# Hybrid transformer block with delta-rule recurrence, sparse attention and MLP

A Trainium2 kernel in Tile, and a series of changes to it. Each change is traced through the code, then its result is given.

The kernel projects 528 tokens (16 lead tokens and four chunks of 128) head by head on the Tensor engine, splitting each operand into `hi` and `lo` parts. `conv` applies a four-tap convolution and SiLU on the Vector and Scalar engines, and each head's follow-up work waits in the list `todo` until `later` traces it, mostly behind a matmul of a following head. Key products scaled by gate decays are inverted by substitution and block products, then drive a recurrence over the chunks. Indexed sparse attention, a gated merge, the output projection and an MLP built from block sums follow. Tiles rotate through tags with few slots; Tile derives the semaphores from accesses in trace order, and `issue_after` adds order on one engine.

## The inputs

The reference program's inputs, by name, type and shape:

~~~text
x: float32 [1, 512, 1024]
meta_tokens: float32 [16, 1024]
pre_mix_norm: float32 [1, 1024]
w_in: float32 [1, 1024, 8280]
conv_w: float32 [1, 4, 3072]
a_log: float32 [1, 8]
dt_bias: float32 [1, 8]
gdn_norm: float32 [1, 128]
w_branch_gdn: float32 [1, 1024, 1024]
w_branch_dsa: float32 [1, 1024, 1024]
w_out: float32 [1, 1024, 1024]
post_mix_norm: float32 [1, 1024]
pre_mlp_norm: float32 [1, 1024]
w_up: float32 [1, 1024, 4096]
w_down: float32 [1, 4096, 1024]
post_mlp_norm: float32 [1, 1024]
~~~

## The kernel

This version passes the check below. Parts that the changes do not touch are left out, as marked.

~~~python
import math
from contextlib import ExitStack
import numpy as np
import concourse.bass as bass
import concourse.tile as tile
from concourse import mybir
from concourse._compat import with_exitstack
F32 = mybir.dt.float32
F32R = mybir.dt.float32r
I32 = mybir.dt.int32
AF = mybir.ActivationFunctionType
ALU = mybir.AluOpType
AX = mybir.AxisListType
PSUM = bass.MemoryType.PSUM
DRAM = bass.MemoryType.DRAM
P = 128
D = 1024
KT = D // P
NM = 16
L = 512
T = NM + L
HT = T // 2
NH = 8
NT = L // P
DFF = 4096
EPS = 1e-6
BIG = 1e30
TOPK = 128
IDX_H = 8
IDX_D = 64
S4 = {"a": 4 * T, "b": 4 * L}
@with_exitstack
def hybrid_block(ctx: ExitStack, tc: tile.TileContext, io: dict):
    nc = tc.nc
    V, S, G, TE = nc.vector, nc.scalar, nc.gpsimd, nc.tensor
    def pool(name, bufs=1, stack=ctx, **kw):
        return stack.enter_context(tc.tile_pool(name=name, bufs=bufs, **kw))
    def f(ap):
        return ap.bitcast(F32)
# ... lines 40 to 49 left out
    def ptile(name, p=None):
        return (p or pp).tile([P, 512], F32, tag="ps", name=name)
    def stile(name):
        return ptile(name, sp)
    def const(name, shape, dt=F32, tag=None):
        return cst.tile(shape, dt, tag=tag or name, name=name)
# ... lines 56 to 58 left out
    tri1 = wk.tile([P, 2, P], F32, tag="tb", name="tri1", bufs=2)
# ... lines 60 to 73 left out
    def wload(src, n, name, room=None):
        raw = wp.tile([P, 1024], F32, tag="raw", name=f"raw_{name}", bufs=2)
        nc.sync.dma_start(raw[:, :n], src)
        if room is None:
            room = [wp.tile([P, 1024], F32R, tag="hl", name=f"{x}_{name}", bufs=5) for x in ("hi", "lo")]
        hi, lo = room
        S.copy(hi[:, :n], raw[:, :n])
        V.tensor_tensor(lo[:, :n], raw[:, :n], f(hi[:, :n]), ALU.subtract)
        return hi, lo
    def rsqrt(out, a, shape, tag):
        p, n = shape
        y, t, h = (wk.tile([P, 40], F32, tag=f"rs_{x}", name=f"{x}_{tag}")[:p, :n] for x in "yth")
        V.tensor_scalar(t.bitcast(I32), a.bitcast(I32), 1, None, ALU.logical_shift_right)
        V.tensor_scalar(y.bitcast(I32), t.bitcast(I32), -1.0, float(0x5F3759DF), ALU.mult, ALU.add)
        V.tensor_scalar(h, a, -0.5, None, ALU.mult)
        for it in range(3):
            if n == 1:
                V.scalar_tensor_tensor(t, y, y, h, ALU.mult, ALU.mult)
            else:
                V.tensor_tensor(t, y, y, ALU.mult)
                V.tensor_tensor(t, t, h, ALU.mult)
            V.scalar_tensor_tensor(out if it == 2 else y, t, 1.5, y, ALU.add, ALU.mult)
    def negabs(out, a):
        V.tensor_scalar(out.bitcast(I32), a.bitcast(I32), -(2**31), None, ALU.bitwise_or)
    def tokcols(t):
        return (0, NM) if t == 0 else (NM + (t - 1) * P, P)
    nhi = npool.tile([P, KT, T], F32R, name="nhi")
    nlo = npool.tile([P, KT, T], F32R, name="nlo")
    rb = const("rb", [P, T])
    sqs = wk.tile([P, T], F32, tag="ca", name="sqs", bufs=2)
    xr = slots.tile([P, KT, T], F32, tag="s1", name="xr")
    sq = [slots.tile([P, 4096], F32, tag=("s5", "s6")[x], name=f"sq{x}")[:, : 4 * T].rearrange("p (k t) -> p k t", t=T) for x in range(2)]
# ... lines 106 to 117 left out
    def token_scales():
# ... lines 119 to 128 left out
        def rows():
            pb, pc = stile("pb"), stile("pc")
            for t in range(5):
                c, n = tokcols(t)
                dg = wk.tile([P, P], F32, tag="cb", name=f"dg{t}", bufs=2)
# ... lines 134 to 141 left out
    marks, todo = [], []
    def later(keep=0, part=None):
        while len(todo) > keep:
            if part is None:
                todo.pop(0)()
            else:
                with tc.issue_after(marks[part].ins):
                    todo.pop(0)()
    def proj_a(w, name, moving=None, m=P, full=True, first=0):
        hi, lo = w
        mh, ml, base = moving if moving is not None else (nhi, nlo, 0 if full else NM)
        marks.clear()
        n2 = (T - first) // 2
        parts = [(ptile(f"pa_{name}_{i}"), first + i * n2, n2) for i in range(2)] if full else [(ptile(f"pa_{name}"), 0, L)]
        for pt, c, n in parts:
            for k in range(KT):
                ws, ms = slice(k * m, (k + 1) * m), slice(base + c, base + c + n)
                TE.matmul(pt[:m, :n], hi[:, ws], mh[:, k, ms], start=(k == 0), stop=False)
                TE.matmul(pt[:m, :n], hi[:, ws], ml[:, k, ms], start=False, stop=False)
                mark = TE.matmul(pt[:m, :n], lo[:, ws], mh[:, k, ms], start=False, stop=(k == KT - 1))
                if k == KT - 1:
                    marks.append(mark)
        return parts
# ... lines 165 to 180 left out
    def small(name, n=5):
        return const(name, [P, n, NH])
# ... lines 183 to 214 left out
    S.activation(egl, gl, AF.Exp)
    V.tensor_tensor(kts, gl, gc, ALU.subtract)
    last_exp = S.activation(kts, kts, AF.Exp)
    gtp = stile("gtp")
    TE.transpose(gtp[:32, 0:P], gc[:, 1:5, :].rearrange("p a b -> p (a b)"), ident)
    TE.transpose(gtp[:NH, P : P + NM], gc[:NM, 0, :], ident[:NM, :NM])
    gts = wk.tile([32, P + NM], F32, tag="cb", name="gts", bufs=2)
    V.tensor_copy(gts[:, 0:P], gtp[:32, 0:P])
    V.tensor_copy(gts[:NH, P : P + NM], gtp[:NH, P : P + NM])
    gcd = dr.tile([32, P], F32, name="gcd")
    gcdm = dr.tile([NH, NM], F32, name="gcdm")
    G.dma_start(gcd, gts[:, 0:P])
    G.dma_start(gcdm, gts[:NH, P : P + NM])
    E = slots.tile([P, 32, P], F32, tag="s2", name="E")
    for h in range(NH):
        G.dma_start(E[:, 4 * h : 4 * h + 4, :], gcd.rearrange("(o j h) c -> h o j c", o=1, h=NH)[h].broadcast_to([P, NT, P]))
    zsp = cst.tile([P, 1024], F32, tag="st", name="zsp", bufs=2)[:NM]
    Em, Lmm = (zsp[:, o : o + P].rearrange("p (h s) -> p h s", s=NM) for o in (768, 896))
    G.dma_start(Em, gcdm.rearrange("(o a) b -> o a b", o=1).broadcast_to([NM, NH, NM]))
    V.tensor_tensor(Em, Em, gc[:NM, 0, :].rearrange("p (h o) -> p h o", o=1).to_broadcast([NM, NH, NM]), ALU.subtract)
    negabs(Em, Em)
    def decay_abs(h):
        e = E[:, 4 * h : 4 * h + 4, :]
        V.tensor_tensor(e, e, gc[:, 1:5, h : h + 1].to_broadcast([P, NT, P]), ALU.subtract)
        negabs(e, e)
    silu = []
    def conv(g, c0, parts_of, out, name, wide=False):
        if wide:
            both = wk.tile([P, 2, T], F32, tag="tb", name=f"cb_{name}", bufs=2)
            cv, y = both[:, 0, :], both[:, 1, : T - c0]
        else:
            cv = wk.tile([P, T], F32, tag="cv", name=f"cv_{name}", bufs=2)
            y = wk.tile([P, T], F32, tag="y", name=f"cy_{name}", bufs=2)[:, : T - c0]
        for pt, c, n in parts_of:
            S.copy(cv[:, c : c + n], pt[:, :n])
        f0 = parts_of[0][1]
        V.tensor_tensor(cv[:, f0:], cv[:, f0:], rb[:, f0:], ALU.mult)
        S.activation(y, cv[:, c0:], AF.Copy, scale=convw[:, g, 3:4])
        for s in range(1, 4):
            o = max(c0, s)
            V.scalar_tensor_tensor(y[:, o - c0 :], cv[:, o - s : T - s], convw[:, g, 3 - s : 4 - s], y[:, o - c0 :], ALU.mult, ALU.add)
        with tc.issue_after(last_exp.ins):
            silu.append(S.activation(y if out is None else out, y, AF.Silu))
        return y
    kT = slots.tile([P, NH, T], F32, tag="s1", name="kT")
    ssk = const("ssk", [P, 2, 5, 4])
    G.memset(ssk[:, :, 0, :], 1.0)
    rk = const("rk", [P, 2, 5, 4])
    a1, a2, a3 = (small(x) for x in ("a1", "a2", "a3"))
    LD = 4 * (32 * P + 32)
    ld = [dr.tile([16, LD], F32, name=f"ld{x}") for x in range(2)]
    lam = slots.tile([P, 4096], F32, tag="s6", name="lam")
    lhs = slots.tile([P, 32, P], F32, tag="s3", name="lhs")
    lt = lam[:, 0:1024].rearrange("p (r s) -> p r s", s=32)
    XL = lam[:, 1024:3072].rearrange("p (i c) -> p i c", c=64)
    L1 = lam[:, 3072:4096].rearrange("p (i c) -> p i c", c=32)
    def keys(h):
        w = wload(io["w_k"][h], 1024, f"k{h}")
        parts = proj_a(w, f"k{h}")
        later(1, 0)
        sq = conv(8 + h, 0, parts, kT[:, h, :], f"k{h}", wide=h % 4 > 1)
        S.activation(sq, kT[:, h, :], AF.Square)
        todo.append(lambda: key_norms(h, sq))
    def key_norms(h, sq):
        ps = stile(f"kss{h}")
        for t in range(5):
            c, n = tokcols(t)
            TE.matmul(ps[:n, t : t + 1], sq[:, c : c + n], one, start=True, stop=True)
        x = h // 4
        S.copy(ssk[:, x, 1:5, h % 4], ps[:, 1:5])
        S.copy(ssk[:NM, x, 0, h % 4 : h % 4 + 1], ps[:NM, 0:1])
    def products(x):
        nonlocal last_exp
        h0 = 4 * x
        if x == 0:
            with tc.issue_after(silu[-1].ins):
                for h in range(NH):
                    e = E[:, 4 * h : 4 * h + 4, :]
                    last_exp = S.activation(e, e, AF.Exp)
                last_exp = S.activation(Em, Em, AF.Exp)
        hh = slice(h0, h0 + 4)
        V.tensor_scalar(ssk[:, x], ssk[:, x], EPS, None, ALU.add)
        rsqrt(rk[:, x].rearrange("p a b -> p (a b)"), ssk[:, x].rearrange("p a b -> p (a b)"), (P, 20), f"k{x}")
        V.tensor_tensor(a2[:, :, hh], rk[:, x], beta[:, :, hh], ALU.mult)
        V.tensor_tensor(a1[:, :, hh], a2[:, :, hh], rk[:, x], ALU.mult)
        V.scalar_tensor_tensor(a3[:, :, hh], a1[:, :, hh], -1.0, egc[:, :, hh], ALU.mult, ALU.mult)
        for h in range(h0, h0 + 4):
            gp = stile(f"gp{h}")
            for j in range(NT):
                kt = kT[:, h, NM + j * P : NM + (j + 1) * P]
                TE.matmul(gp[:, j * P : (j + 1) * P], kt, kt, start=True, stop=True)
            for j in range(NT):
                V.scalar_tensor_tensor(lhs[:, 4 * h + j, :], gp[:, j * P : (j + 1) * P], a1[:, 1 + j, h : h + 1], E[:, 4 * h + j, :], ALU.mult, ALU.mult)
        ii = slice(16 * x, 16 * x + 16)
        G.dma_start(ld[x][:, : P * P].rearrange("i (c s) -> c i s", s=P), lhs[:, ii, :])
        rd = G.dma_start(lt[64 * x : 64 * x + 64], ld[x].rearrange("i (b q) -> (i b) q", b=4)[:, : 32 * P].rearrange("p (r c) -> p r c", c=P)[:, :, 0:32])
        with tc.issue_after(rd.ins):
            for q in range(2):
                r1, r2 = slice(64 * q, 64 * q + 32), slice(64 * q + 32, 64 * q + 64)
                G.tensor_copy(L1[r2, ii, :], lhs[r2, ii, r1])
            G.tensor_copy(XL[64:128, ii, :], lhs[64:128, ii, 0:64])
    for h in range(NH):
        keys(h)
        if h > 3:
            decay_abs(2 * h - 8)
            decay_abs(2 * h - 7)
    products(0)
    def products_lead():
        gpm = stile("gpm")
        for h in range(NH):
            TE.matmul(gpm[:NM, h * NM : (h + 1) * NM], kT[:, h, 0:NM], kT[:, h, 0:NM], start=True, stop=True)
        for h in range(NH):
            V.scalar_tensor_tensor(Lmm[:, h, :], gpm[:NM, h * NM : (h + 1) * NM], a1[:NM, 0, h : h + 1], Em[:, h, :], ALU.mult, ALU.mult)
    xd = dr.tile([32, 4, 32, 32], F32, name="xd")
    yd = dr.tile([32, 4, 32, 32], F32, name="yd")
    lm_ = dr.tile([NH, NM, NM], F32, name="lm_")
    ym_ = dr.tile([NH, NM, NM], F32, name="ym_")
    def substitute(nlane, n, lt, x, tmp):
        G.memset(x, 0.0)
        G.memset(x.rearrange("p a b -> p (a b)")[:, 0 : n * n : n + 1], 1.0)
        for s in range(n - 1):
            a, b = n - 1 - s, s + 1
            tv = tmp[:, : a * b].rearrange("p (a b) -> p a b", b=b)
            V.tensor_tensor(tv, lt[:, s + 1 :, s : s + 1].to_broadcast([nlane, a, b]), x[:, s : s + 1, :b].to_broadcast([nlane, a, b]), ALU.mult)
            V.tensor_tensor(x[:, s + 1 :, :b], x[:, s + 1 :, :b], tv, ALU.subtract)
            yield
        V.tensor_copy(tmp.rearrange("p (a b) -> p a b", b=n), x.rearrange("p a b -> p b a"))
    Ym = const("Ym", [NM, NH, NM])
    Y = [slots.tile([P, S4[x]], F32, tag=f"s4{x}", name=f"Y{x}")[:, :2048].rearrange("p (i c) -> p i c", c=P) for x in "ab"]
    def inverse():
        lx, ltmp = (wk.tile([P, 1024], F32, tag="tb", name=f"sub{x}", bufs=2) for x in range(2))
# ... lines 346 to 352 left out
        for b in (2, 0, 1, 3):
# ... lines 354 to 356 left out
            if b < 3:
                G.dma_start((XL[r, :, r] if b < 2 else L1[r]), xd[:, b].rearrange("i r s -> r i s"))
        yield
        zl, zx = (zsp[:NH, o : o + 256].rearrange("p (a b) -> p a b", b=NM) for o in (0, 256))
        G.dma_start(zl, lm_)
        zt = zsp[:NH, 512:768]
        yield from substitute(NH, NM, zl, zx, zt)
        G.dma_start(ym_.rearrange("h s c -> h (s c)"), zt)
        G.dma_start(Ym, ym_.rearrange("h s c -> s h c"))
    inv = inverse()
    def advance(n):
        for _ in range(n):
            next(inv, None)
    vb = slots.tile([P, 32, P], F32, tag="s5", name="vb")
    vbm = cst.tile([NM, NH, P], F32, tag="st", name="vbm", bufs=2)
    for h in range(NH):
        w = wload(io["w_v"][h], 1024, f"v{h}")
        parts = proj_a(w, f"v{h}")
        later(1, 0)
        vT = conv(16 + h, 0, parts, None, f"v{h}")
        if h == 1:
            products(1)
            products_lead()
            G.dma_start(lm_.rearrange("h r s -> r h s"), Lmm)
            G.affine_select(E, E, pattern=[[0, 32], [1, P]], compare_op=ALU.is_ge, fill=0.0, base=0, channel_multiplier=-1)
        advance(3 if h > 3 else 0)
        def value_rows(h=h, vT=vT):
            ps, pm = stile(f"vtp{h}"), stile(f"vtm{h}")
            for j in range(NT):
                TE.transpose(ps[:, j * P : (j + 1) * P], vT[:, NM + j * P : NM + (j + 1) * P], ident)
            TE.transpose(pm[:NM, 0:P], vT[:, 0:NM], ident)
            for j in range(NT):
                S.mul(vb[:, 4 * h + j, :], ps[:, j * P : (j + 1) * P], a2[:, 1 + j, h : h + 1])
            S.mul(vbm[:, h, :], pm[:NM, 0:P], a2[:NM, 0, h : h + 1])
        todo.append(value_rows)
    qT = slots.tile([P, NH, L], F32, tag="s3", name="qT")
    ssq = const("ssq", [P, NT, NH])
    for h in range(NH):
        w = wload(io["w_q"][h], 1024, f"q{h}")
        q = qT[:, h, :]
        parts = proj_a(w, f"q{h}", first=NM - 4)
        later(1, 0)
        sq = conv(h, NM, parts, q, f"q{h}")
        S.activation(sq, q, AF.Square)
        def scores(h=h, q=q, sq=sq):
            ps = stile(f"qss{h}")
            for j in range(NT):
                TE.matmul(ps[:, j : j + 1], sq[:, j * P : (j + 1) * P], one, start=True, stop=True)
            S.copy(ssq[:, :, h], ps[:, 0:NT])
            pa = stile(f"qk{h}")
            for j in range(NT):
                c = j * P
                TE.matmul(pa[:, c : c + P], kT[:, h, NM + c : NM + c + P], q[:, c : c + P], start=True, stop=True)
            e = E[:, 4 * h : 4 * h + 4, :]
            V.tensor_tensor(e, pa.rearrange("p (j c) -> p j c", c=P), e, ALU.mult)
        todo.append(scores)
        advance(5)
    later()
    rq, rqq = small("rq", NT), small("rqq", NT)
    advance(60)
    V.tensor_scalar(ssq, ssq, EPS, None, ALU.add)
    rsqrt(rq.rearrange("p a b -> p (a b)"), ssq.rearrange("p a b -> p (a b)"), (P, 32), "q")
    V.tensor_scalar(rq, rq, float(P) ** -0.5, None, ALU.mult)
    V.scalar_tensor_tensor(rqq, rq, 1.0 / P, rq, ALU.mult, ALU.mult)
    def rows_part(pt, pairs, lhs, t, cs, first=True, last=True):
        for i, (c, (hi, lo)) in enumerate(pairs):
            for kk in range(2):
# ... lines 424 to 428 left out
                TE.matmul(pt, ll, whi, start=False, stop=end)
    def proj_half(src, name, lhs, evac, chunks=4, room=lambda: None, order=range(NT)):
        pts = [stile(f"{name}{t}") for t in range(4)]
        for c in range(chunks):
            w = wload(src[c], 1024, f"{name}{c}", room())
            for t in order:
                rows_part(pts[t], [(c, w)], lhs, t, slice(0, 512), c == 0, c == chunks - 1)
        for t in order:
            evac(pts[t], t)
    def proj_rows(src, name, lhs, evac, done, more, room):
        proj_half(src[0], f"{name}a", lhs, lambda pt, t: evac(pt, t, 0, 512, 0))
        ws = [(c, wload(src[1, c], 1024, f"{name}b{c}", room[c])) for c in range(4)]
# ... lines 441 to 450 left out
    zn = slots.tile([P, NT, D], F32, tag="s6", name="zn")
    def z_products():
        for hf in range(4):
            ws = [wload(io["w_z"][hf, c], 1024, f"z{hf}{c}") for c in range(2)]
            for t in range(NT):
                pt = ptile(f"pb_z{hf}{t}")[:, :256]
                ts = slice(NM + t * P, NM + (t + 1) * P)
                for k in range(KT):
# ... lines 459 to 462 left out
                    if k % (KT // 2) == KT // 2 - 1 and k < KT - 1:
                        yield mm
                zg = wk.tile([P, T], F32, tag=("y", "cv")[t % 2], name=f"zg{hf}{t}", bufs=2)[:, :256]
                S.activation(zg, pt, AF.Silu, scale=rn[:, 1 + t : 2 + t])
                V.tensor_tensor(
                    zn[:, t, hf * 256 : hf * 256 + 256].rearrange("p (a b) -> p a b", b=P), zg.rearrange("p (a b) -> p a b", b=P),
                    gnh.rearrange("p (o b) -> p o b", o=1).to_broadcast([P, 2, P]), ALU.mult,
                )
                yield mm
    zgen = z_products()
    filled = None
    def fill(n):
        nonlocal filled
        for _ in range(n):
            filled = next(zgen, filled)
    def behind():
        return tc.issue_after(filled.ins) if filled is not None else ExitStack()
    fill(5)
    Mt = wk.tile([P, 1024], F32, tag="tb", name="Mt", bufs=2)
    for half in range(2):
        pm, py = stile(f"pm{half}"), stile(f"py{half}")
        with behind():
            for q in range(2):
                r1, r2 = slice(64 * q, 64 * q + 32), slice(64 * q + 32, 64 * q + 64)
                for i in range(16):
                    e = half * 16 + i
                    TE.matmul(pm[r1, 32 * i : 32 * i + 32], L1[r2, e, :], Y[half][r2, i, r2], start=True, stop=True)
        fill(1)
        for q in range(2):
            r1 = slice(64 * q, 64 * q + 32)
            S.copy(Mt[r1, half * 512 : half * 512 + 512], pm[r1, :])
        with behind():
            for q in range(2):
                r1 = slice(64 * q, 64 * q + 32)
                for i in range(16):
                    e = half * 16 + i
                    TE.matmul(py[r1, 32 * i : 32 * i + 32], (L1 if q else XL)[r1, e, 0:32], Mt[r1, 32 * e : 32 * e + 32], start=True, stop=True)
        fill(1)
        for q in range(2):
            r1, r2 = slice(64 * q, 64 * q + 32), slice(64 * q + 32, 64 * q + 64)
            S.mul(Y[half][r1, :, r2], py[r1, :].rearrange("p (a b) -> p a b", b=32), -1.0)
        V.transpose(XL[32:64, half * 16 : half * 16 + 16, 0:32], Y[half][0:32, :, 32:64])
    for qd in range(4):
        pm, py = stile(f"pm2{qd}"), stile(f"py2{qd}")
        M2 = wk.tile([64, 512], F32, tag="tb", name=f"M2{qd}", bufs=2)
        with behind():
            for i in range(8):
                e = qd * 8 + i
                TE.matmul(pm[:64, 64 * i : 64 * i + 64], XL[64:128, e, :], Y[e // 16][64:128, e % 16, 64:128], start=True, stop=True)
        S.copy(M2[:, :512], pm[:64, :])
        fill(1 if qd < 3 else 0)
        with behind():
            for i in range(8):
                e = qd * 8 + i
                TE.matmul(py[:64, 64 * i : 64 * i + 64], XL[0:64, e, :], M2[:, 64 * i : 64 * i + 64], start=True, stop=True)
        S.mul(Y[qd // 2][0:64, qd % 2 * 8 : qd % 2 * 8 + 8, 64:128], py[:64, :].rearrange("p (a b) -> p a b", b=64), -1.0)
    fill(99)
    def ktok(cols, n, col, h0, name):
        ps = stile(f"ktp{name}")
        for i in range(4):
            TE.transpose(ps[:n, i * P : (i + 1) * P], kT[:, h0 + i, cols], ident)
        kt = wk.tile([P, 512], F32, tag="cc", name=f"kt{name}", bufs=2)[:n].rearrange("p (a b) -> p a b", b=P)
        V.tensor_tensor(kt, ps[:n].rearrange("p (a b) -> p a b", b=P), kts[:n, col, h0 : h0 + 4].rearrange("p (a o) -> p a o", o=1).to_broadcast([n, 4, P]), ALU.mult)
        return kt
    def hs(i):
        return slice(i * P, (i + 1) * P)
    def recurrence():
        st = cst.tile([P, NH, P], F32, tag="st", name="st_m", bufs=2)
        grp = (0, 4)
        kt = [ktok(slice(0, NM), NM, 0, h0, f"m{h0}") for h0 in grp]
        for a, h0 in enumerate(grp):
            pw, pu = stile(f"pwm{h0}"), stile(f"pum{h0}")
            for i in range(4):
                TE.matmul(pw[:NM, hs(i)], Ym[:, h0 + i, :], vbm[:, h0 + i, :], start=True, stop=True)
            wsb = wk.tile([P, 512], F32, tag="cb", name=f"wm{h0}", bufs=2)[:NM]
            S.copy(wsb, pw[:NM, :])
            for i in range(4):
                TE.matmul(pu[:, hs(i)], kt[a][:, i, :], wsb[:, hs(i)], start=True, stop=True)
            S.copy(st[:, h0 : h0 + 4, :].rearrange("p a b -> p (a b)"), pu)
        for j in range(NT):
            last = j == NT - 1
            c = slice(NM + j * P, NM + (j + 1) * P)
            st2 = None if last else cst.tile([P, NH, P], F32, tag="st", name=f"st_{j}", bufs=2)
            sso = wk.tile([P, NH], F32, tag="sso", name=f"sso{j}", bufs=2)
            osb = wk.tile([P, NH, P], F32, tag="tb", name=f"osb{j}", bufs=2)
            pk, R, pw, wsb, kt = {}, {}, {}, {}, {}
            for h0 in grp:
                pk[h0] = stile(f"pk{j}{h0}")
                for i in range(4):
                    TE.matmul(pk[h0][:, hs(i)], kT[:, h0 + i, c], st[:, h0 + i, :], start=True, stop=True)
            for h0 in grp:
                R[h0] = wk.tile([P, 512], F32, tag="ca", name=f"R{j}{h0}", bufs=2)
                for i in range(4):
                    h = h0 + i
                    V.scalar_tensor_tensor(R[h0][:, hs(i)], pk[h0][:, hs(i)], a3[:, 1 + j, h : h + 1], vb[:, 4 * h + j, :], ALU.mult, ALU.add)
            for h0 in grp:
                pw[h0] = stile(f"pw{j}{h0}")
                for i in range(4):
                    TE.matmul(pw[h0][:, hs(i)], Y[h0 // 4][:, 4 * i + j, :], R[h0][:, hs(i)], start=True, stop=True)
                wsb[h0] = wk.tile([P, 512], F32, tag="cb", name=f"w{j}{h0}", bufs=2)
# ... lines 563 to 590 left out
            ro = wk.tile([P, NH], F32, tag="ro", name=f"ro{j}", bufs=2)
# ... lines 592 to 598 left out
    def split(hi, lo, src):
        S.copy(hi, src)
        V.tensor_tensor(lo, src, f(hi), ALU.subtract)
    def rope_tables(name):
        tb = wk.tile([P, 2, T], F32, tag="tb", name=f"tb_{name}", bufs=2)
        nc.sync.dma_start(tb, io[name])
        for i in range(2):
            V.tensor_tensor(tb[:, i, :], tb[:, i, :], rb, ALU.mult)
        return tb
    def rope(parts, tb, half, base, out, name, np_=P):
        for pt, c, n in parts:
            u = wk.tile([P, T], F32, tag="y", name=f"ru_{name}{c}", bufs=2)
# ... lines 611 to 619 left out
    ik = cst.tile([P, 2, T], F32R, tag="st", name="ik", bufs=2)
    ikr = wk.tile([P, T], F32, tag="cv", name="ikr", bufs=2)
# ... lines 622 to 626 left out
    iq = slots.tile([P, 8, L], F32R, tag="s1", name="iq")
    def index_queries(m):
        w = wload(io["w_iq"][m], 1024, f"iq{m}")
        r = wk.tile([P, T], F32, tag="cv", name=f"iqr{m}", bufs=2)[:, :L]
# ... lines 631 to 639 left out
    ak = slots.tile([P, S4["a"]], F32R, tag="s4a", name="ak").rearrange("p (x g t) -> p x g t", x=2, g=2)
    mask = slots.tile([P, S4["b"]], F32, tag="s4b", name="mask")[:, : sum(nks)]
    def index_scores(i):
# ... lines 643 to 645 left out
        for h in range(IDX_H):
            qs = slice(i * P, (i + 1) * P)
            r = wk.tile([P, T], F32, tag="ca", name=f"ir{i}{h}", bufs=2)[:, :nk]
# ... lines 649 to 659 left out
    def gate(wname, m, out):
        w = wload(io[wname][m], 1024, f"{wname}{m}")
        ((pt, _, _),) = proj_a(w, f"{wname}{m}", full=False)
        V.tensor_tensor(out, pt, rb[:, NM:], ALU.mult)
        S.activation(out, out, AF.Tanh, scale=0.5)
    yhi = slots.tile([P, NH, L], F32R, tag="s3", name="yhi")
    ylo = slots.tile([P, NH, L], F32R, tag="s2", name="ylo")
    mg = slots.tile([P, KT, L], F32, tag="s5", name="mg")
    def gdn_rows():
        for h in range(NH):
            ps = stile(f"yt{h}")
            for j in range(NT):
                TE.transpose(ps[:, j * P : (j + 1) * P], zn[:, j, h * P : (h + 1) * P], ident)
            split(yhi[:, h, :], ylo[:, h, :], ps)
    def gate_a(m):
        gate("w_ga", m, mg[:, m, :])
    def branch_a(m):
        w = wload(io["w_bg"][m], 1024, f"bg{m}")
        ((pt, _, _),) = proj_a(w, f"bg{m}", moving=(yhi, ylo, 0), full=False)
        V.scalar_tensor_tensor(mg[:, m, :], mg[:, m, :], 1.0, pt, ALU.add, ALU.mult)
# ... lines 680 to 683 left out
    av = [cst.tile([P, 5, 256], F32R, tag="st", name=f"av{x}", bufs=2) for x in range(2)]
    V.memset(misc, 0.0)
    S.copy(av[0][0:96, 4, :], misc[:, 0:256])
    for g in range(2):
        w = wload(io["w_ak"][g], 1024, f"ak{g}")
        r = wk.tile([P, T], F32, tag="cv", name=f"akr{g}", bufs=2)
        rope(proj_a(w, f"ak{g}"), tba, 64, 0, r, f"ak{g}")
        split(ak[:, 0, g, :], ak[:, 1, g, :], r)
    for g in range(2):
        w = wload(io["w_av"][g], 1024, f"av{g}")
        vT = wk.tile([P, T], F32, tag="cv", name=f"avT{g}", bufs=2)
# ... lines 695 to 706 left out
    def queries(g, r_):
        if r_ == 0:
            aq.append(slots.tile([P, 2, 4, L], F32R, tag=("s6", "s3")[g], name=f"aq{g}"))
        w = wload(io["w_aq"][4 * g + r_], 1024, f"aq{g}{r_}")
        query_done(g, r_, proj_a(w, f"aq{g}{r_}", full=False))
    def query_done(g, r_, parts):
        a = aq[g]
        r = wk.tile([P, T], F32, tag="cv", name=f"aqr{g}{r_}", bufs=2)[:, :L]
        rope(parts, tba, 64, NM, r, f"aq{g}{r_}")
        split(a[:, 0, r_, :], a[:, 1, r_, :], r)
    for r_ in range(4):
        queries(0, r_)
    for i in range(NT):
        nk = nks[i]
        mk = mask[:, offs[i] : offs[i] + nk]
        m8 = wk.tile([P, 8], F32, tag="m8", name=f"m8{i}", bufs=2)
        if i == 0:
            rev = wk.tile([P, 512], F32, tag="cc", name="rev", bufs=2)[:, :nk]
# ... lines 725 to 737 left out
    lms = slots.tile([P, 2, 4, T], F32, tag="s1", name="lms")
    scale = float(P) ** -0.5
    pm3 = [wk.tile([P, 512], F32R, tag="cc", name=f"pm3{x}", bufs=2)[0:96, :] for x in range(2)]
    for x in range(2):
        S.copy(pm3[x], misc[:, 0:512])
    sgb = slots.tile([P, KT, L], F32, tag="s2", name="sgb")
    aq.append(slots.tile([P, 2, 4, L], F32R, tag="s3", name="aq1"))
# ... lines 745 to 764 left out
    def dense_piece():
        nonlocal passed
        passed = next(dense, passed)
    def after_piece():
        return tc.issue_after(passed.ins) if passed is not None else ExitStack()
    def softmax(g, i):
# ... lines 771 to 775 left out
        mx = wk.tile([P, 3, 4], F32, tag="mx", name=f"mx{i}{g}", bufs=2)
# ... lines 777 to 792 left out
        nm, sm, rs = (wk.tile([P, 4], F32, tag=x, name=f"{x}{i}{g}", bufs=2) for x in ("nm", "sm", "rs"))
# ... lines 794 to 808 left out
    def values(g, i, lm):
# ... lines 810 to 813 left out
        for t in range(i + 2):
# ... lines 815 to 828 left out
            else:
                ph = wk.tile([P, 512], F32R, tag="ca", name=f"ph{i}{g}{t}", bufs=2)
                pl = wk.tile([P, 512], F32R, tag="cb", name=f"pl{i}{g}{t}", bufs=2)
# ... lines 832 to 852 left out
    mhi = slots.tile([P, KT, L], F32R, tag="s1", name="mhi")
    mlo_ = [slots.tile([P, S4[x]], F32R, tag=f"s4{x}", name=f"mlo{x}")[:, :2048].rearrange("p (k t) -> p k t", t=L) for x in "ab"]
    mlo = [mlo_[k // 4][:, k % 4, :] for k in range(KT)]
    for m in range(KT):
# ... lines 857 to 865 left out
        tm = wk.tile([P, T], F32, tag="y", name=f"tm{m}", bufs=2)[:, :L]
# ... lines 867 to 869 left out
    h2 = slots.tile([P, NT, D], F32, tag="s3", name="h2")
    gx = slots.tile([P, 4, D], F32, tag="s5", name="gx")
# ... lines 872 to 877 left out
    xs = slots.tile([P, NT, D], F32, tag="s6", name="xs")
    nc.sync.dma_start(xs, io["x"].rearrange("(t p) d -> p t d", p=P))
    ss2 = const("ss2", [P, NT, 4])
    last_n2 = None
    def rms(out, a, t, sc_, name):
        v = wk.tile([P, 1], F32, tag="rv", name=f"rv_{name}", bufs=2)
        if a.shape[-1] > 1:
            V.reduce_sum(v, a, axis=AX.X)
            a = v
        V.tensor_scalar(v, a, sc_, EPS, ALU.mult, ALU.add)
        rsqrt(out, v, (P, 1), name)
    def mix_done(t, n):
        r1 = wk.tile([P, 1], F32, tag="r1", name=f"r1{t}", bufs=2)
        rms(r1, ss2[:, t, :n], t, 0.25 / D, f"mix{t}")
        V.tensor_scalar(r1, r1, 0.5, None, ALU.mult)
        for b in range(2):
            x = slice(512 * b, 512 * b + 512)
            V.scalar_tensor_tensor(h2[:, t, x], h2[:, t, x], r1, xs[:, t, x], ALU.mult, ALU.add)
    bop = {x: mp.tile([P, 2, 4, 256], F32R, name=f"bop{x}") for x in ("B11", "B21", "B22", "T1")}
    F = [cst.tile([P, 1024], F32, tag="st", name=f"F0{x}", bufs=2) for x in range(2)] + [wk.tile([P, 1024], F32, tag="tb", name=f"F1{x}", bufs=2) for x in range(2)]
    def fblock(b, t):
        return F[2 * b + t // 2][:, 512 * (t % 2) : 512 * (t % 2) + 512].rearrange("p (k t) -> p k t", t=P)
    def operand(x, t_, src):
        nonlocal last_n2
        if x == "B12" and x not in bop:
            t = slots.tile([P, 2, 2, 4, 256], F32R, tag="s1", name="b12t2")
            bop["B12"] = bop["T3"] = t[:, 0]
            bop["T2"] = t[:, 1]
        o = bop[x][:, :, :, t_ % 2 * P : t_ % 2 * P + P]
        S.copy(o[:, 0], src)
        last_n2 = V.tensor_tensor(o[:, 1], src, f(o[:, 0]), ALU.subtract)
    def mix_more(t):
# ... lines 910 to 917 left out
    def token_sums():
        for t in (2, 3):
            b11, b21, b12, b22 = (fblock(b, u) for u in (t - 2, t) for b in range(2))
            V.tensor_tensor(b11, b12, b11, ALU.subtract)
            operand("T1", t, b11)
            V.tensor_tensor(b12, b22, b12, ALU.subtract)
            V.tensor_tensor(b22, b22, b11, ALU.subtract)
            operand("T2", t, b22)
            V.tensor_tensor(b21, b21, b22, ALU.subtract)
        for t in (2, 3):
            operand("T3", t, fblock(0, t))
        t4 = [cst.tile([P, 1024], F32R, tag="st", name=f"t4{x}", bufs=2) for x in range(2)]
        for t in (0, 1):
            o = [x.rearrange("p (k t) -> p k t", t=256)[:, :, t * P : t * P + P] for x in t4]
            S.copy(o[0], fblock(1, t))
            V.tensor_tensor(o[1], fblock(1, t), f(o[0]), ALU.subtract)
        bop["T4"] = t4
    def mlp_scale():
        sm = wk.tile([P, NT], F32, tag="s1", name="s1n", bufs=2)
        for t in range(NT):
            S.activation(gx[:, 1, :], h2[:, t, :], AF.Square, accum_out=sm[:, t : t + 1])
        V.tensor_scalar(sm, sm, 1.0 / D, EPS, ALU.mult, ALU.add)
        rsqrt(rmlp, sm, (P, NT), "n2")
        V.tensor_tensor(rmlp, rmlp, rmlp, ALU.mult)
        V.scalar_tensor_tensor(rmd, rmlp, 1.0 / D, rmlp, ALU.mult, ALU.mult)
    def o_evac(pt, t, c0, n, i):
        cs = slice(c0, c0 + n)
        V.tensor_tensor(h2[:, t, cs], pt, gpost[:, cs], ALU.mult)
        jk = wk.tile([P, T], F32, tag="ca", name=f"jk{i}{t}", bufs=2)[:, :n]
        S.activation(jk, pt, AF.Square, accum_out=ss2[:, t, i : i + 1])
    def quarters_of(t):
        return [t[:, i, :] for i in range(4)]
    room = quarters_of(slots.tile([P, 4, 1024], F32R, tag="s2", name="oroom"))
    proj_rows(io["w_out"], "o", lambda k, t: (mhi[:, k, t * P : (t + 1) * P], mlo[k][:, t * P : (t + 1) * P]), o_evac, mix_done, mix_more,
              (room[0:2], room[2:4], None, None))
    gfin = [wk.tile([P, 512], F32, tag="cc", name=f"gfin{x}", bufs=2) for x in range(2)]
    for x in range(2):
        G.dma_start(gfin[x], io["post_mlp_norm"][:, 512 * x : 512 * x + 512].broadcast_to([P, 512]))
    acc_ = [slots.tile([P, S4[x]], F32, tag=f"s4{x}", name=f"macc{x}")[:, :2048].rearrange("p (t d) -> p t d", d=D) for x in "ab"]
    acc = [acc_[t // 2][:, t % 2, :] for t in range(NT)]
    ss3 = const("ss3", [P, NT, 4])
    NG = DFF // 512
# ... lines 960 to 962 left out
    def pair(name):
        nonlocal turn
        turn += 1
        x = turn % (4 if "pair" in side else 3)
        if x == 3:
            return side["pair"]
        hi = wp.tile([P, 1024], F32R, tag="hl", name=f"hi_{name}", bufs=5)
        return [hi, side["lo"] if x == 2 and "lo" in side else wp.tile([P, 1024], F32R, tag="hl", name=f"lo_{name}", bufs=5)]
    def up_block(i, k, g):
        return io["w_up"][4 * g + 2 * i : 4 * g + 2 * i + 2, :, 512 * k : 512 * k + 512].rearrange("m p c -> p m c")
    def load(raw, i, k, g):
        nc.sync.dma_start(raw.rearrange("p (m c) -> p m c", m=2), up_block(i, k, g))
    def parts(raw, room):
        split(room[0], room[1], raw)
        return room
# ... lines 978 to 985 left out
    def copied(pt, tag, name):
        t = wk.tile([P, T], F32, tag=tag, name=name, bufs=2)[:, :L]
        S.copy(t, pt)
        return t
    def hidden(g, i, j, a, b=None):
        u = wk.tile([P, T], F32, tag="y", name=f"u{g}{i}{j}", bufs=2)[:, :L]
# ... lines 992 to 999 left out
    def up_plain(g):
        early = quarters_of(slots.tile([P, 4, 1024], F32R, tag="s2", name="eroom"))
        ws = [wload(io["w_up"][4 * g + m], 1024, f"up{g}{m}", (early[0:2], early[2:4], None, None)[m]) for m in range(4)]
        us[g] = slots.tile([P, 2, 4, L], F32R, tag="s6", name=f"u{g}")
        for j in range(2):
            for i in range(2):
                pt = ptile(f"up{g}{i}{j}")
                for m in range(2):
                    hi, lo = ws[2 * i + m]
                    o = pt[:, 256 * m : 256 * m + 256]
                    for k in range(KT):
                        b = bop[f"B{k // 4 + 1}{j + 1}"]
                        ks = slice(k * P, (k + 1) * P)
                        for n, (x, y) in enumerate(((hi, 0), (hi, 1), (lo, 0))):
                            TE.matmul(o, x[:, ks], b[:, y, k % 4, :], start=m + k + n == 0, stop=m == 1 and k == KT - 1 and n == 2, skip_group_check=True)
                hidden(g, i, j, pt)
    def up(g):
        nm = f"up{g}"
        if g == 1:
            R = {"21": gx[:, 2, :], "22": gx[:, 3, :]}
            for x in ("11", "12"):
                R[x] = wp.tile([P, 1024], F32, tag="raw", name=f"raw_{nm}{x}", bufs=2)
        else:
            R = {x: side["R"][:, i, :] for i, x in enumerate(("11", "12", "21", "22"))}
        if "S" not in side:
            side["S"] = wk.tile([P, 1024], F32, tag="tb", name="Ssum", bufs=2)
            side["lo"] = wk.tile([P, 1024], F32R, tag="tb", name="lo_side", bufs=2)
        s_ = side["S"]
        for x in ("11", "21", "22", "12"):
            load(R[x], int(x[0]) - 1, int(x[1]) - 1, g)
        X = ptile(f"{nm}X")
        product(X, parts(R["11"], pair(f"{nm}A11")), bop["B11"], True)
        E1 = copied(X, "cb", f"E1{g}")
        us[g] = slots.tile([P, 2, 4, L], F32R, tag="s2", name=f"u{g}")
        V.tensor_tensor(s_, R["21"], R["22"], ALU.add)
        Y = ptile(f"{nm}Y")
        product(Y, parts(s_, pair(f"{nm}S1")), bop["T1"], True)
        E5 = copied(Y, "ca", f"E5{g}")
        V.tensor_tensor(s_, s_, R["11"], ALU.subtract)
        product(X, parts(s_, pair(f"{nm}S2")), bop["T2"], False)
        U = copied(X, "cv", f"U{g}")
        V.tensor_tensor(s_, R["12"], s_, ALU.subtract)
        product(Y, parts(s_, pair(f"{nm}S4")), bop["B22"], False)
        hidden(g, 0, 1, U, Y)
        V.tensor_tensor(R["21"], R["11"], R["21"], ALU.subtract)
        product(X, parts(R["21"], pair(f"{nm}S3")), bop["T3"], False)
        hidden(g, 1, 1, E5, X)
        Z = ptile(f"{nm}Z")
        product(Z, parts(R["12"], pair(f"{nm}A12")), bop["B21"], True)
        hidden(g, 0, 0, E1, Z)
        product(X, parts(R["22"], pair(f"{nm}A22")), bop["T4"], False)
        hidden(g, 1, 0, X)
    def lhs(gs):
        def get(k, t):
            return tuple(us[gs[k // 4]][:, x, k % 4, t * P : (t + 1) * P] for x in range(2))
        return get
    def down(gs):
        g = gs[-1]
        def evac(pt, t, hf):
            a = acc[t][:, 512 * hf : 512 * hf + 512]
            if gs[0] == 0:
                S.copy(a, pt)
            else:
                V.tensor_tensor(a, a, pt, ALU.add)
        for hf in range(2):
            c0 = 2 * (gs[0] % 2)
            n = 2 * len(gs)
            proj_half(io["w_down"][g // 2][hf][c0 : c0 + n], f"d{g}{hf}", lhs(gs), lambda pt, t: evac(pt, t, hf), n, lambda: pair("d"), (2, 3, 0, 1))
    def down_last(g):
        def d_evac(pt, t, c0, n, i, end):
            a = acc[t][:, c0 : c0 + n]
            V.tensor_tensor(a, a, pt, ALU.add)
            jk = wk.tile([P, T], F32, tag="ca", name=f"jd{i}{t}", bufs=2)[:, :n]
            if end:
                V.tensor_tensor_reduce(out=jk, in0=a, in1=a, scale=1.0, scalar=0.0, op0=ALU.mult, op1=ALU.add, accum_out=ss3[:, t, i : i + 1])
            else:
                S.activation(jk, a, AF.Square, accum_out=ss3[:, t, i : i + 1])
            G.tensor_tensor(a, a, gfin[c0 // 512][:, c0 % 512 : c0 % 512 + n], ALU.mult)
        def out(t, n):
            r3 = wk.tile([P, 1], F32, tag="r1", name=f"r3{t}", bufs=2)
            rms(r3, ss3[:, t, :n], t, rmd[:, t : t + 1], f"fin{t}")
            V.tensor_tensor(r3, r3, rmlp[:, t : t + 1], ALU.mult)
            for x in (slice(0, 512), slice(512, 1024)) if n == 2 else (slice(0, 512), slice(512, 768), slice(768, 1024)):
                o = acc[t][:, x]
                V.scalar_tensor_tensor(o, o, r3, h2[:, t, x], ALU.mult, ALU.add)
                nc.sync.dma_start(io["out"][t * P : (t + 1) * P, x], o)
        ws = [[(c, wload(io["w_down"][g // 2][hf][2 * (g % 2) + c], 1024, f"d{g}{hf}{c}", pair("d"))) for c in range(2)] for hf in range(2)]
        order = (2, 3, 0, 1)
        for t in order:
            end = t == order[-1]
            cuts = (0, 512, 768, 1024) if end else (0, 512, 1024)
            for i in range(len(cuts) - 1):
                n, hf = cuts[i + 1] - cuts[i], cuts[i] // 512
                pt = stile(f"d{g}{t}{i}")[:, :n]
                rows_part(pt, ws[hf], lhs((g,)), t, slice(cuts[i] - 512 * hf, cuts[i + 1] - 512 * hf))
                d_evac(pt, t, cuts[i], n, i, end and i == 2)
            out(t, len(cuts) - 1)
    up_plain(0)
    token_sums()
    down((0,))
    mlp_scale()
    up(1)
    down((1,))
    side["pair"] = quarters_of(slots.tile([P, 4, 1024], F32R, tag="s5", name="side_pair"))[0:2]
    turn = 3
    side["R"] = slots.tile([P, 4, 1024], F32, tag="s6", name="R")
# ... lines 1106 to 1113 left out
def layout(x, meta_tokens, pre_mix_norm, w_in, conv_w, a_log, dt_bias, gdn_norm, w_branch_gdn, w_branch_dsa, w_out,
           post_mix_norm, pre_mlp_norm, w_up, w_down, post_mlp_norm):
    def cols(w, c0, n, width=P):
        k = w.shape[0] // P
        a = np.asarray(w)[:, c0 : c0 + n * width].reshape(k, P, n, width)
        return a.transpose(2, 1, 0, 3).reshape(n, P, k * width)
# ... lines 1120 to 1130 left out
    def quarters(w):
        a = np.asarray(w).reshape(2, 4, P, 4, 256)
        return a.transpose(3, 0, 2, 1, 4).reshape(4, 2, P, 1024)
    def rows(w):
        a = np.asarray(w).reshape(-1, 4, 2, P, 2, 512)
        return a.transpose(0, 4, 1, 3, 2, 5).reshape(-1, 2, 4, P, 1024)
    def table(dim):
        e = (-(np.arange(0, dim, 2, dtype=np.float32)) / np.float32(dim)).astype(np.float64)
        inv = (10000.0**e).astype(np.float32)
        ang = np.arange(T, dtype=np.float32)[None, :] * inv[:, None]
        c, s = np.cos(ang), np.sin(ang)
        r = P // dim
        return np.stack([np.tile(np.concatenate([c, c]), (r, 1)), np.tile(np.concatenate([-s, s]), (r, 1))], axis=1).astype(np.float32)
# ... lines 1144 to 1153 left out
OUT = "out"
def kernel(**inputs):
# ... lines 1156 to 1159 left out
    io = {k: nc.dram_tensor(k, a.shape, mybir.dt.from_np(a.dtype), kind="ExternalInput").ap() for k, a in arrays.items()}
    io[OUT] = nc.dram_tensor(OUT, (L, D), F32, kind="ExternalOutput").ap()
# ... lines 1162 to 1166 left out
~~~

## The check

Each version is built for the chip and then run in the instruction-level simulator with its race detector on. The run must end, and the outputs must be finite and agree with the reference within bounds. A version can fail by a data race (a PSUM bank conflict among them), a semaphore race, a deadlock, NaN or inf, wrong values, a read of memory that it has not written, or a refusal by the build. The simulator fills memory that was never written with NaN and refuses most reads of bytes that still belong to an earlier tile. Tile gives a tile its slot at its first write; tiles of one tag take their slots in the order in which the code first writes them, while other ready work may be reordered; a deadlock over slots is found when the kernel is built.

## Change 1, to the kernel above

~~~diff
--- before.py
+++ after.py
@@ -238,13 +238,13 @@
         V.tensor_tensor(e, e, gc[:, 1:5, h : h + 1].to_broadcast([P, NT, P]), ALU.subtract)
         negabs(e, e)
     silu = []
-    def conv(g, c0, parts_of, out, name, wide=False):
+    def conv(g, c0, parts_of, out, name, wide=False, room="y"):
         if wide:
             both = wk.tile([P, 2, T], F32, tag="tb", name=f"cb_{name}", bufs=2)
             cv, y = both[:, 0, :], both[:, 1, : T - c0]
         else:
             cv = wk.tile([P, T], F32, tag="cv", name=f"cv_{name}", bufs=2)
-            y = wk.tile([P, T], F32, tag="y", name=f"cy_{name}", bufs=2)[:, : T - c0]
+            y = wk.tile([P, T], F32, tag=room, name=f"cy_{name}", bufs=2)[:, : T - c0]
         for pt, c, n in parts_of:
             S.copy(cv[:, c : c + n], pt[:, :n])
         f0 = parts_of[0][1]
@@ -372,8 +372,8 @@
     for h in range(NH):
         w = wload(io["w_v"][h], 1024, f"v{h}")
         parts = proj_a(w, f"v{h}")
-        later(1, 0)
-        vT = conv(16 + h, 0, parts, None, f"v{h}")
+        later(1 if h < 2 else 2, 0)
+        vT = conv(16 + h, 0, parts, None, f"v{h}", room=("y", "ca")[h % 2])
         if h == 1:
             products(1)
             products_lead()
@@ -395,8 +395,8 @@
         w = wload(io["w_q"][h], 1024, f"q{h}")
         q = qT[:, h, :]
         parts = proj_a(w, f"q{h}", first=NM - 4)
-        later(1, 0)
-        sq = conv(h, NM, parts, q, f"q{h}")
+        later(2, 0)
+        sq = conv(h, NM, parts, q, f"q{h}", room=("y", "ca")[h % 2])
         S.activation(sq, q, AF.Square)
         def scores(h=h, q=q, sq=sq):
             ps = stile(f"qss{h}")
@@ -1095,7 +1095,8 @@
                 d_evac(pt, t, cuts[i], n, i, end and i == 2)
             out(t, len(cuts) - 1)
     up_plain(0)
-    token_sums()
+    with tc.issue_after(last_n2.ins):
+        token_sums()
     down((0,))
     mlp_scale()
     up(1)
~~~

The change lets `conv` take its `y` tile from a chosen tag, alternates value and query heads between "y" and "ca" while deferring their follow-up work one step longer, and traces `token_sums` under `issue_after(last_n2.ins)`. Two things are to be checked: whether each `vT` and `sq` keeps its slot until its deferred `value_rows` or `scores` reads it, and whether the edge to `last_n2` leaves `token_sums` schedulable.

After `keys(7)`, `todo` holds `key_norms` for heads 6 and 7. `later(1 if h < 2 else 2, 0)` pops 6 at value head 0 and 7 at value head 1, ahead of `products(1)`. From value head 2 on, two tasks stay queued and a third is appended, so a head's task is traced three heads later, across the step from values to queries too. Tags "y" and "ca" have `bufs=2` and alternate by parity, so from value head 4 on a head's `y` tile takes the slot of the head four earlier. Value heads 0 and 2 follow key heads 4 and 5 on "y", whose readers were traced by `keys(7)`. From value head 4 on, the earlier head's reader was traced one head before, and the bare `later()` drains the last three queries. Every tile outlives its reader.

`last_n2` is the `V.tensor_tensor` of `operand`. `up_plain` looks up `bop["B12"]`, which `operand` inserts, so `last_n2` is set by then. The `with` fixes its target on entry, so all edges run from later Vector instructions back to it. Its destination got its slot at `S.copy(o[:, 0], src)`, so it waits for no slot that `token_sums` frees, and no circle forms.

Verdict: it passes the check.

Result: the version passed the check.

## Change 2, on top of change 1

~~~diff
--- before.py
+++ after.py
@@ -372,7 +372,7 @@
     for h in range(NH):
         w = wload(io["w_v"][h], 1024, f"v{h}")
         parts = proj_a(w, f"v{h}")
-        later(1 if h < 2 else 2, 0)
+        later(2, 0)
         vT = conv(16 + h, 0, parts, None, f"v{h}", room=("y", "ca")[h % 2])
         if h == 1:
             products(1)
@@ -885,7 +885,14 @@
             V.reduce_sum(v, a, axis=AX.X)
             a = v
         V.tensor_scalar(v, a, sc_, EPS, ALU.mult, ALU.add)
-        rsqrt(out, v, (P, 1), name)
+        root(out, v, name)
+    def root(out, v, name):
+        y, t, h = (wk.tile([P, 1], F32, tag=f"rt_{x}", name=f"{x}_{name}", bufs=2) for x in "yth")
+        S.activation(y, v, AF.Sqrt)
+        V.tensor_scalar(h, v, -0.5, None, ALU.mult)
+        V.reciprocal(y, y)
+        V.scalar_tensor_tensor(t, y, y, h, ALU.mult, ALU.mult)
+        V.scalar_tensor_tensor(out, t, 1.5, y, ALU.add, ALU.mult)
     def mix_done(t, n):
         r1 = wk.tile([P, 1], F32, tag="r1", name=f"r1{t}", bufs=2)
         rms(r1, ss2[:, t, :n], t, 0.25 / D, f"mix{t}")
~~~

The change makes every value head call `later(2, 0)` and replaces the `rsqrt` in `rms` with `root`, a `Sqrt` activation, a reciprocal and one refinement step. Two things are to be checked: whether all `key_norms` writes to `ssk` for heads 4 to 7 are traced before `products(1)` reads them, and whether `root` yields the reciprocal square root to the accuracy `mix_done` and `out` need.

`keys` calls `later(1, 0)` and then appends one task, so after head 7 `todo` holds `key_norms` for heads 6 and 7. At value head 0, `later(2, 0)` finds two entries, pops nothing, and `value_rows` makes three. At value head 1 it pops only head 6. The same iteration then calls `products(1)` with head 7 still queued.

`key_norms(7)` is what writes `ssk[:, 1, 1:5, 3]`. The `G.memset` covers only index 0 of the five columns. `V.tensor_scalar(ssk[:, x], ssk[:, x], EPS, None, ALU.add)` therefore reads 20 values per partition, 4 of them never written. Head 7 is popped at value head 2, so Tile sees its write as coming after this read and cannot order it in front.

In `root`, `y` is the reciprocal of the square root and `h` is `-0.5 * v`, so the output is `(1.5 - 0.5 * v * y * y) * y`, one Newton step. The Trainium skill's "ScalarE: Activation LUTs" measures `Sqrt` within 58 ULP on [1,2); the step squares that error, so this place is sound. The unwritten key norms of head 7 decide.

Verdict: it reads memory that it has not written, or goes out of bounds.

Result: the version read memory that it had not written, or went out of bounds.

~~~text
RuntimeError: Attempt to read data for sbuf tensor ssk_331 (id: 51) accessed memory that's partially uninitialized
~~~

## Change 3, on top of change 1

~~~diff
--- before.py
+++ after.py
@@ -231,8 +231,9 @@
     zsp = cst.tile([P, 1024], F32, tag="st", name="zsp", bufs=2)[:NM]
     Em, Lmm = (zsp[:, o : o + P].rearrange("p (h s) -> p h s", s=NM) for o in (768, 896))
     G.dma_start(Em, gcdm.rearrange("(o a) b -> o a b", o=1).broadcast_to([NM, NH, NM]))
-    V.tensor_tensor(Em, Em, gc[:NM, 0, :].rearrange("p (h o) -> p h o", o=1).to_broadcast([NM, NH, NM]), ALU.subtract)
-    negabs(Em, Em)
+    def decay_abs_lead():
+        V.tensor_tensor(Em, Em, gc[:NM, 0, :].rearrange("p (h o) -> p h o", o=1).to_broadcast([NM, NH, NM]), ALU.subtract)
+        negabs(Em, Em)
     def decay_abs(h):
         e = E[:, 4 * h : 4 * h + 4, :]
         V.tensor_tensor(e, e, gc[:, 1:5, h : h + 1].to_broadcast([P, NT, P]), ALU.subtract)
@@ -299,12 +300,9 @@
         V.tensor_tensor(a1[:, :, hh], a2[:, :, hh], rk[:, x], ALU.mult)
         V.scalar_tensor_tensor(a3[:, :, hh], a1[:, :, hh], -1.0, egc[:, :, hh], ALU.mult, ALU.mult)
         for h in range(h0, h0 + 4):
-            gp = stile(f"gp{h}")
             for j in range(NT):
-                kt = kT[:, h, NM + j * P : NM + (j + 1) * P]
-                TE.matmul(gp[:, j * P : (j + 1) * P], kt, kt, start=True, stop=True)
-            for j in range(NT):
-                V.scalar_tensor_tensor(lhs[:, 4 * h + j, :], gp[:, j * P : (j + 1) * P], a1[:, 1 + j, h : h + 1], E[:, 4 * h + j, :], ALU.mult, ALU.mult)
+                b = lhs[:, 4 * h + j, :]
+                V.scalar_tensor_tensor(b, b, a1[:, 1 + j, h : h + 1], E[:, 4 * h + j, :], ALU.mult, ALU.mult)
         ii = slice(16 * x, 16 * x + 16)
         G.dma_start(ld[x][:, : P * P].rearrange("i (c s) -> c i s", s=P), lhs[:, ii, :])
         rd = G.dma_start(lt[64 * x : 64 * x + 64], ld[x].rearrange("i (b q) -> (i b) q", b=4)[:, : 32 * P].rearrange("p (r c) -> p r c", c=P)[:, :, 0:32])
@@ -316,15 +314,15 @@
     for h in range(NH):
         keys(h)
         if h > 3:
-            decay_abs(2 * h - 8)
-            decay_abs(2 * h - 7)
+            with tc.issue_after(silu[h - 1].ins):
+                decay_abs(2 * h - 8)
+                decay_abs(2 * h - 7)
+                if h == NH - 1:
+                    decay_abs_lead()
     products(0)
     def products_lead():
-        gpm = stile("gpm")
         for h in range(NH):
-            TE.matmul(gpm[:NM, h * NM : (h + 1) * NM], kT[:, h, 0:NM], kT[:, h, 0:NM], start=True, stop=True)
-        for h in range(NH):
-            V.scalar_tensor_tensor(Lmm[:, h, :], gpm[:NM, h * NM : (h + 1) * NM], a1[:NM, 0, h : h + 1], Em[:, h, :], ALU.mult, ALU.mult)
+            V.scalar_tensor_tensor(Lmm[:, h, :], Lmm[:, h, :], a1[:NM, 0, h : h + 1], Em[:, h, :], ALU.mult, ALU.mult)
     xd = dr.tile([32, 4, 32, 32], F32, name="xd")
     yd = dr.tile([32, 4, 32, 32], F32, name="yd")
     lm_ = dr.tile([NH, NM, NM], F32, name="lm_")
@@ -885,7 +883,14 @@
             V.reduce_sum(v, a, axis=AX.X)
             a = v
         V.tensor_scalar(v, a, sc_, EPS, ALU.mult, ALU.add)
-        rsqrt(out, v, (P, 1), name)
+        root(out, v, name)
+    def root(out, v, name):
+        y, t, h = (wk.tile([P, 1], F32, tag=f"rt_{x}", name=f"{x}_{name}", bufs=2) for x in "yth")
+        S.activation(y, v, AF.Sqrt)
+        V.tensor_scalar(h, v, -0.5, None, ALU.mult)
+        V.reciprocal(y, y)
+        V.scalar_tensor_tensor(t, y, y, h, ALU.mult, ALU.mult)
+        V.scalar_tensor_tensor(out, t, 1.5, y, ALU.add, ALU.mult)
     def mix_done(t, n):
         r1 = wk.tile([P, 1], F32, tag="r1", name=f"r1{t}", bufs=2)
         rms(r1, ss2[:, t, :n], t, 0.25 / D, f"mix{t}")
~~~

The change removes the key-product matmuls from `products` and `products_lead`, which now scale `lhs` and `Lmm` in place, moves the `Em` steps into `decay_abs_lead`, and computes `rms` through `root`. Two things are to be checked: whether `Em` has been through `decay_abs_lead` before `products(0)` exponentiates it, and whether `lhs` and `Lmm` hold the raw key products when they are scaled.

`decay_abs_lead()` is called in the key loop at `h == NH - 1`, before `products(0)`. Its two steps are Vector instructions, while `silu[h - 1]` is on the Scalar engine, so the block adds no edge; `Em` is written there and read by the later `S.activation(Em, Em, AF.Exp)`. That place holds.

`lhs` is allocated on tag "s3" just before `keys`. Each `keys(h)` writes `kT[:, h, :]` and queues `key_norms`, whose matmuls go to `kss` and whose copies go to `ssk`. The matmuls into `gp` and the step that wrote `lhs` from `gp` are gone from `products`. Now `b = lhs[:, 4 * h + j, :]` is both output and first input of `V.scalar_tensor_tensor(b, b, ...)`. At `h = 0`, `j = 0` in `products(0)` this is the tile's first write, so it gains its slot there and reads 128 columns that nothing has filled.

`Lmm` has the same fault in `products_lead`. That is traced only at value head 1 and needs the exponential of `Em`, traced behind all eight for `E`, so `lhs` comes first in the trace.

Verdict: it reads memory that it has not written, or goes out of bounds.

Result: the version read memory that it had not written, or went out of bounds.

~~~text
RuntimeError: Attempt to read data for sbuf tensor lhs_338 (id: 57) accessed memory that's uninitialized
~~~
